# A change to a kernel

A Trainium2 kernel in raw Bass. Each change is traced through the code before it is run; then its result is given, and at the end why.

## The inputs

From the reference program:

~~~python
D_MODEL = 1024
BATCH = 1
SEQ = 4096
DEPTH = 1
CHUNK = 64
N_MIXERS = 4
HEAD_DIM = 64
W_MIX = D_MODEL
N_HEADS = W_MIX // HEAD_DIM
N_KV_HEADS = 4
KV_W = N_KV_HEADS * HEAD_DIM
SWA_WINDOW = 128
SWA_PREV_CHUNKS = SWA_WINDOW // CHUNK - 1
CHUNK_PREV = 8
REL_CLIP = 128
CONV_WIDTH = 3
N_MEM = 256
MEM_HEADS = 4
MEM_HEAD_DIM = 128
MEM_W = MEM_HEADS * MEM_HEAD_DIM
BRANCH_W = W_MIX + MEM_W
DECAY_LORA = 64
ICLR_LORA = 64
RWKV_HEADS = N_HEADS
RWKV_HEAD_DIM = HEAD_DIM
GN_EPS = 64e-5
NORM_EPS = 1e-6
NEG_INF = -1e30
P_A = 3 * W_MIX
P_B = W_MIX + 2 * KV_W
P_C = 3 * W_MIX
P_D = 3 * W_MIX + DECAY_LORA + ICLR_LORA
P_MIX = (P_A, P_B, P_C, P_D)
kernel_name = 'interleaved_chunk_causal_hybrid_trunk'
_drawn_inputs = setup_inputs
def setup_inputs(seed: int = 0) -> dict:
    key = jax.random.key(seed)
    ks = jax.random.split(key, 26)
    f32 = jnp.float32
    def nrm(k, shape, scale):
        return jax.random.normal(k, shape, f32) * scale
    n_a, n_b, n_c, n_d = _n_of(0), _n_of(1), _n_of(2), _n_of(3)
    extra = BRANCH_W + MEM_W
    return {
        'x': nrm(ks[0], (BATCH, SEQ, D_MODEL), 1.0),
        'mem': nrm(ks[1], (BATCH, N_MEM, D_MODEL), 1.0),
        'pre_norm': 1.0 + nrm(ks[2], (DEPTH, D_MODEL), 0.1),
        'post_norm': 1.0 + nrm(ks[3], (DEPTH, D_MODEL), 0.1),
        'mem_norm': 1.0 + nrm(ks[4], (DEPTH, D_MODEL), 0.1),
        'w_mem_kv': nrm(ks[5], (DEPTH, D_MODEL, 2 * MEM_W), D_MODEL ** -0.5),
        'w_out': nrm(ks[6], (DEPTH, BRANCH_W, D_MODEL), BRANCH_W ** -0.5),
        'w_in_a': nrm(ks[7], (n_a, D_MODEL, P_A + extra), D_MODEL ** -0.5),
        'conv_a': nrm(ks[8], (n_a, CONV_WIDTH, W_MIX), CONV_WIDTH ** -0.5),
        'w_in_b': nrm(ks[9], (n_b, D_MODEL, P_B + extra), D_MODEL ** -0.5),
        'sinks_b': nrm(ks[10], (n_b, N_HEADS), 1.0),
        'w_in_c': nrm(ks[11], (n_c, D_MODEL, P_C + extra), D_MODEL ** -0.5),
        'relbias_c': nrm(ks[12], (n_c, N_HEADS, 2 * REL_CLIP + 1), 0.5),
        'w_in_d': nrm(ks[13], (n_d, D_MODEL, P_D + extra), D_MODEL ** -0.5),
        'mu_d': jax.random.uniform(ks[14], (n_d, P_D), f32, 0.0, 1.0),
        'w0_d': jax.random.uniform(ks[15], (n_d, W_MIX), f32, -2.0, 4.0),
        'w2_d': nrm(ks[16], (n_d, DECAY_LORA, W_MIX), DECAY_LORA ** -0.5),
        'a0_d': nrm(ks[17], (n_d, W_MIX), 0.5),
        'a2_d': nrm(ks[18], (n_d, ICLR_LORA, W_MIX), ICLR_LORA ** -0.5),
        'kk_d': 0.85 + nrm(ks[19], (n_d, W_MIX), 0.1),
        'ka_d': 1.0 + nrm(ks[20], (n_d, W_MIX), 0.1),
        'rk_d': nrm(ks[21], (n_d, W_MIX), 0.1),
        'lnw_d': 1.0 + nrm(ks[22], (n_d, W_MIX), 0.1),
        'lnb_d': nrm(ks[23], (n_d, W_MIX), 0.02),
    }
def setup_inputs(seed=0):
    import zlib
    import numpy as np
    out = dict(_drawn_inputs(seed))
    spreads = {}
    factors = {'mem_norm': 7.083}
    for name, (base, spread) in spreads.items():
        noise = np.random.default_rng([zlib.crc32(name.encode()), seed]).standard_normal(out[name].shape)
        drawn = base * np.exp(spread * noise) if base else spread * noise
        out[name] = __import__('jax').numpy.asarray(drawn.astype(out[name].dtype))
    for name, factor in factors.items():
        out[name] = (out[name] * factor).astype(out[name].dtype)
    return out
~~~

## The kernel

This version passes the check below. Parts that the changes do not touch are left out, as marked.

~~~python
from contextlib import ExitStack
import concourse.bass as bass
from concourse import mybir
P = 128
D = 1024
SEQ = 4096
T = 512
NT = SEQ // T
SUB = T // P
KT = D // P
HK = KT // 2
CONV = 3
HALO = CONV - 1
MH = 4
HD = 128
NM = 256
MT = NM // P
BR = D + MH * HD
BT = BR // P
HALF = 512
EPS = 1e-6
SCALE = HD ** -0.5
MACROS = NT // 2
PAIRS = 20
# ... lines 25 to 33 stand in the diff
UNIT_OF = {}
KV_UNIT = {}
for _p in range(ALL_PAIRS):
# ... lines 37 to 47 left out
def count(kinds, p):
    return sum(KINDS[n % PAIRS] in kinds for n in range(p))
def trunk(nc, x, x_t, mem, in_gains, post_g, conv, w_in, w_kv, w_out, out):
# ... lines 51 to 55 left out
    with ExitStack() as ctx:
        base = -(-nc.sbuf_base // 64) * 64
        KB = 1024
        def at(name, offset, shape, dt=f32):
            return nc.alloc_sbuf_tensor_at(name, [P] + list(shape), dt, offset=base + offset)
        def sem(name):
            return ctx.enter_context(nc.semaphore(name))
# ... lines 63 to 85 stand in the diff
        ones = at("ones", C_AT, [P])
        ident = at("ident", C_AT + 512, [P])
# ... lines 88 to 90 left out
        eps = at("eps", C_AT + 1280, [1])
# ... lines 92 to 97 left out
        ysd = at("ysd", C_AT + 1504, [2])
# ... lines 99 to 117 left out
        pt_hi = at("pt_hi", X_AT + 20 * KB, [MT, T], f32r)
        pt_lo = at("pt_lo", X_AT + 24 * KB, [MT, T], f32r)
        mem_raw = at("mem_raw", Z_AT, [MH, T])
# ... lines 121 to 128 stand in the diff
        bank_a = [psum[:, 0, :], psum[:, 1, :]]
        bank_x = psum[:, 2, :]
        bank_b = psum[:, 3, :]
        token_sums = psum[:, 4, :]
# ... lines 133 to 138 left out
        q_kept = nc.dram_tensor("q_kept", [MACROS, MH, 2, P, T], f32, kind="Internal").ap()
        m_kept = nc.dram_tensor("m_kept", [MACROS, MH, 2, P, T], f32, kind="Internal").ap()
        g_kept = nc.dram_tensor("g_kept", [MACROS, KT, 2, P, T], f32, kind="Internal").ap()
        consts_set = sem("consts_set")
# ... lines 143 to 149 stand in the diff
        m_kept_dma = sem("m_kept_dma")
        g_kept_dma = sem("g_kept_dma")
        mem_dma = sem("mem_dma")
        kv_dma = sem("kv_dma")
        w_sum = sem("w_sum")
# ... lines 155 to 160 stand in the diff
        sd_done = sem("sd_done")
        rs_done = sem("rs_done")
        normed = sem("normed")
        t_made = sem("t_made")
        hop_hi_done = sem("hop_hi_done")
        hop_lo_done = sem("hop_lo_done")
# ... lines 167 to 169 left out
        c12_done = sem("c12_done")
        c22_done = sem("c22_done")
        c11_done = sem("c11_done")
        copied = sem("copied")
        silu_done = sem("silu_done")
        z_done = sem("z_done")
        halo_in = sem("halo_in")
        halo_out = sem("halo_out")
        tap2_done = sem("tap2_done")
        tap1_done = sem("tap1_done")
        tap0_done = sem("tap0_done")
        b_used = sem("b_used")
        gated = sem("gated")
# ... lines 183 to 220 left out
        block = ctx.enter_context(nc.Block())
        Y11, Y12 = x_in[:, 0, 0:HK, :], x_in[:, 1, 0:HK, :]
        Y21, Y22 = x_in[:, 0, HK:, :], x_in[:, 1, HK:, :]
        Y_OF = [Y11, Y12, Y12, Y22, Y11, Y21, Y21]
        def flat(ap):
# ... lines 226 to 246 stand in the diff
                             x_t[2 * m + tile][:, half * HK:(half + 1) * HK, :]).then_inc(x_dma[n], 16)
            def load_unit(u, kept):
                slot = u % SLOTS
                sp.wait_ge(unit_done, u - SLOTS + 1)
# ... lines 251 to 273 stand in the diff
                for i in range(PAIRS):
                    p = m * PAIRS + i
                    for r in range(PRODUCTS):
# ... lines 277 to 333 left out
        def _(pool):
# ... lines 335 to 343 left out
            def kept_as(kept, m, f):
                return kept[m, 2 * f:2 * f + 2].rearrange("f t p n -> p (f t) n")
            for p in range(ALL_PAIRS):
                m, i = divmod(p, PAIRS)
                kind = KINDS[i]
                if kind == "q":
                    pool.wait_ge(c12_done, p + 1)
# ... lines 351 to 363 stand in the diff
                if n >= 2:
                    pool.wait_ge(out_dma[n % 2], 16 * (n // 2))
                pool.dma_start(x_res[:, n % 2, :], x[n * P:(n + 1) * P, :]).then_inc(x_res_dma[n % 2], 16)
            pool.wait_ge(gated, 4 * 4 * MACROS)
            load_residual(0)
            load_residual(1)
            for n in range(NT * SUB):
                pool.wait_ge(y_final, 2 * n + 2)
                pool.dma_start(out[n * P:(n + 1) * P, :], x_res[:, n % 2, :]).then_inc(out_dma[n % 2], 16)
                if n + 2 < NT * SUB:
                    load_residual(n + 2)
            for n in range(2):
# ... lines 376 to 391 stand in the diff
                nc.scalar.activation(sums_of(tile)[:, 0:n], token_sums[:, 0:n], ACT.Sqrt, scale=1.0 / D,
                                     bias=eps[:]).then_inc(sd_done, 1)
            def build_hi(u, src):
                slot = u % SLOTS
                if u >= SLOTS:
                    act.wait_ge(unit_done, u - SLOTS + 1)
                    if u < UNITS0:
                        act.wait_ge(slot_kept[slot], 16 * (u // SLOTS))
                nc.scalar.activation(slots[:, slot, 0, :], src, ACT.Copy).then_inc(w_hi, 1)
# ... lines 401 to 407 stand in the diff
            def kv_hi(b, half):
                act.wait_ge(kv_dma, 16 * (b + 1))
                build_hi(KV_UNIT[b, half], raw_kv[:, half, :])
            def operand_hi(m, r):
# ... lines 412 to 424 stand in the diff
                    act.wait_ge(t_made, 4 * m + 4)
                nc.scalar.activation(hop_hi[:, r, :, :], Y_OF[r], ACT.Copy).then_inc(hop_hi_done, 1)
            def evacuate(p, r):
                m, i = divmod(p, PAIRS)
                kind, a = KINDS[i], bank_a[p % 2]
                if r in (R1, R5, R6, R4):
# ... lines 431 to 483 stand in the diff
                if b < MH:
                    if part == 0:
# ... lines 486 to 489 left out
                    nc.scalar.activation(v_t[:], kv_out, ACT.Copy).then_inc(v_copied, 1)
                else:
# ... lines 492 to 515 stand in the diff
                for r in range(PRODUCTS):
                    step = i * PRODUCTS + r
# ... lines 518 to 533 stand in the diff
                            k = step - 45
                            act.wait_ge(mem_dma, 16)
                            if k == 0:
# ... lines 537 to 543 stand in the diff
                        if step == 62:
                            act.wait_ge(normed, NT * KT + KT)
                            act.wait_ge(hop_lo_done, MACROS * PRODUCTS)
                            nc.scalar.activation(mem_hi[:], mem_in[:], ACT.Copy).then_inc(mem_hi_done, 1)
                    if p in KV_AFTER and r in (R5, R6):
# ... lines 549 to 559 stand in the diff
            def query(n):
# ... lines 561 to 633 left out
                    conv_split(step + 4)
# ... lines 635 to 643 stand in the diff
                dve.wait_ge(sd_done, tile + 1)
                dst = sums_of(tile)[:, 0:n]
                nc.vector.reciprocal(dst, dst).then_inc(rs_done, 1)
            def norm(tile, k):
                dve.wait_ge(rs_done, tile + 1)
                row = x_in[:, tile % 2, k, :]
                nc.vector.scalar_tensor_tensor(out=row, in0=row, scalar=gains[:, 0, k:k + 1], in1=sums_of(tile)[:],
# ... lines 651 to 660 stand in the diff
                    dve.wait_ge(t_made, 4 * m + 2)
                    dst, a, b = Y11, Y12, Y11
                else:
                    dve.wait_ge(hop_lo_done, m * PRODUCTS + R2 + 1)
                    dst, a, b = Y21, Y21, Y12
                nc.vector.tensor_tensor(dst, a, b, ALU.subtract).then_inc(t_made, 1)
            def operand_lo(m, r):
                dve.wait_ge(hop_hi_done, m * PRODUCTS + r + 1)
# ... lines 669 to 691 stand in the diff
                slot = u % SLOTS
                dve.wait_ge(w_hi, u + 1)
                nc.vector.tensor_tensor(slots[:, slot, 1, :], unit_source(p, r), slots[:, slot, 0, :].bitcast(f32),
                                        ALU.subtract).then_inc(w_lo, 1)
            def build(u):
                if u < UNITS0:
                    p, r = divmod(u + 1, PRODUCTS)
                    if r in (R5, R6, R3, R7) and u + 1 < UNITS0:
                        weight_sum(p, r)
                    unit_lo(u)
# ... lines 702 to 706 left out
            def keys_values(b):
                dve.wait_ge(kv_hi_done, b + 1)
                if b < MH:
                    nc.vector.tensor_tensor(k_lo[:, b, :], kv_out, k_hi[:, b, :].bitcast(f32),
                                            ALU.subtract).then_inc(kv_lo_done, 1)
                else:
# ... lines 713 to 784 stand in the diff
                elif r != R4:
                    dve.wait_ge({R3: c12_done, R7: c22_done, R2: c11_done}[r], p + 1)
                if kind == "u":
                    dst, done = zb[:, n, HALO:], z_done
                    if r == R4:
                        dve.wait_ge(copied, count("qc", p))
                else:
                    dst, done = mix[:, n, :], (b_used if kind == "b" else gated)
                    if kind == "b":
                        dve.wait_ge(tap0_done, 4 * group + n + 1)
                nc.vector.tensor_tensor(dst, src, dst, ALU.mult).then_inc(done, 1)
            def convolve(p, n):
                group = conv_group(p)
# ... lines 798 to 817 left out
                dst = mix[:, n, :]
                nc.vector.tensor_scalar(dst, z[:, 2:2 + T], w[:, 2:3], None, ALU.mult).then_inc(tap2_done, 1)
                dve.wait_ge(tap2_done, k + 1)
                nc.vector.scalar_tensor_tensor(out=dst, in0=z[:, 1:1 + T], scalar=w[:, 1:2], in1=dst,
                                               op0=ALU.mult, op1=ALU.add).then_inc(tap1_done, 1)
                dve.wait_ge(tap1_done, k + 1)
# ... lines 824 to 857 stand in the diff
            operand_lo(0, R4)
            for p in range(ALL_PAIRS):
                m, i = divmod(p, PAIRS)
                kind = KINDS[i]
                for r in range(PRODUCTS):
# ... lines 863 to 872 left out
                    if kind == "u" and r == R4:
                        convolve(p, 0)
                    if kind == "b" and r in (R1, R5, R6):
# ... lines 876 to 912 stand in the diff
                            inverse(NT, NM)
                        if 58 <= step < 62:
                            dve.wait_ge(rs_done, NT + 1)
# ... lines 916 to 920 left out
                        if step == 63:
                            dve.wait_ge(mem_hi_done, 1)
                            nc.vector.tensor_tensor(mem_lo[:], mem_in[:], mem_hi[:].bitcast(f32),
                                                    ALU.subtract).then_inc(mem_lo_done, 1)
                    if p in KV_AFTER and r in (R5, R6):
# ... lines 926 to 950 stand in the diff
                                        ALU.subtract).then_inc(wo_lo_done, 1)
            def query(n):
                dve.wait_ge(q_hi_done, n + 1)
                nc.vector.tensor_tensor(q_lo[:], q_raw[:], q_hi[:].bitcast(f32), ALU.subtract).then_inc(q_lo_done, 1)
# ... lines 955 to 1043 left out
        def _(pe):
            def product(dst, left, right, first, last):
                (a, b), (c, d) = left, right
# ... lines 1047 to 1056 stand in the diff
                return slots[:, u % SLOTS, 0, :], slots[:, u % SLOTS, 1, :]
            def unit_ready(u):
                if u in BUILT:
                    pe.wait_ge(w_lo, BUILT[u] + 1)
# ... lines 1061 to 1110 left out
            def turn_values(b):
                pe.wait_ge(v_copied, b - MH + 1)
                if b > MH:
                    pe.wait_ge(kv_lo_done, b)
                for a in range(MT):
# ... lines 1116 to 1134 stand in the diff
                    if p - 1 in KV_AFTER and r == R5 and KV_AFTER.index(p - 1) >= MH:
                        turn_values(KV_AFTER.index(p - 1))
# ... lines 1137 to 1190 left out
def kernel(**inputs):
# ... lines 1192 to 1194 left out
    w_in = np.asarray(inputs["w_in_a"])[0]
    w_out = np.asarray(inputs["w_out"])[0]
    w_kv = np.asarray(inputs["w_mem_kv"])[0]
    b_col, c_col, u_col, gate_col, q_col = 0, D, 2 * D, 3 * D, 3 * D + BR
# ... lines 1199 to 1208 stand in the diff
        "mem": np.asarray(inputs["mem"])[0].reshape(NM, KT, P).transpose(2, 1, 0),
        "in_gains": np.stack([np.asarray(inputs[g])[0].reshape(KT, P).T for g in ("pre_norm", "mem_norm")], axis=1),
# ... lines 1211 to 1217 left out
    arrays, args = {}, []
    for name, a in ins.items():
        arrays[f"in_{name}"] = np.ascontiguousarray(a)
        args.append(nc.dram_tensor(f"in_{name}", list(a.shape), mybir.dt.from_np(a.dtype), kind="ExternalInput").ap())
# ... lines 1222 to 1225 left out
~~~

## The check

Each version is built for the chip and then run in the instruction-level simulator with its race detector on. The run must end, and the outputs must be finite and agree with the reference within bounds. A version can fail by a data race, a semaphore race, a deadlock, NaN or inf, wrong values, a read of memory that it has not written, or a refusal by the build. The simulator fills memory that was never written with NaN and refuses most reads of bytes that still belong to an earlier tile.

## Change 1, to the kernel above

~~~diff
--- before.py
+++ after.py
@@ -25,9 +25,11 @@
 PRODUCTS = 7
 ALL_PAIRS = MACROS * PAIRS
 UNITS0 = PAIRS * PRODUCTS
-KINDS = ["q", "q", "m", "m"] + ["c", "u", "b", "g"] * 4
+KINDS = ["m", "m"] + ["c", "u", "b", "g"] * 4 + ["q", "q"]
+FIRST_C, FIRST_Q = 2, 18
 R1, R5, R6, R3, R7, R2, R4 = range(PRODUCTS)
-SLOTS = 6
+SLOTS = 4
+CHUNKS = 6
 UNIT = 2 * HALF
 KV_BLOCKS = 2 * MH
 KV_AFTER = [3 * PAIRS + 10 + b for b in range(KV_BLOCKS)]
@@ -63,23 +65,22 @@
         hop_hi = at("hop_hi", 0, [PRODUCTS, HK, T], f32r)
         hop_lo = at("hop_lo", 56 * KB, [PRODUCTS, HK, T], f32r)
         slots = at("slots", 112 * KB, [SLOTS, 2, HALF], f32r)
-        X_AT = 136 * KB
+        raws = at("raws", 128 * KB, [CHUNKS, HALF])
+        X_AT = 140 * KB
         x_in = at("x_in", X_AT, [2, KT, T])
-        raw_b = at("raw_b", X_AT + 24 * KB, [4, HALF])
-        Z_AT = 168 * KB
+        Z_AT = 172 * KB
         zb = at("zb", Z_AT, [4, HALO + T])
         M_AT = Z_AT + 4 * (HALO + T) * 4
         mix = at("mix", M_AT, [4, T])
-        raw_a = at("raw_a", M_AT, [4, HALF])
         U_AT = M_AT + 8 * KB
         s1 = at("s1", U_AT, [T])
         p5 = at("p5", U_AT + 2 * KB, [T])
         u2 = at("u2", U_AT + 4 * KB, [T])
-        ut = at("ut", U_AT + 6 * KB, [2, T])
-        st = at("st", U_AT + 10 * KB, [T])
-        Q_AT = U_AT + 12 * KB
+        st = at("st", U_AT + 6 * KB, [T])
+        Q_AT = U_AT + 8 * KB
         sqt = at("sqt", Q_AT, [2, T])
         acc = at("acc", Q_AT + 4 * KB, [T])
+        first_sq = at("first_sq", 56 * KB, [2, KT, T])
         S_AT = Q_AT + 6 * KB
         st_w = at("st_w", S_AT, [2, HALF])
         C_AT = S_AT + 4 * KB
@@ -121,8 +122,8 @@
         conv_raw = at("conv_raw", Z_AT + 8 * KB, [KT, P])
         q_raw = at("q_raw", Z_AT + 12 * KB, [T])
         m_raw = at("m_raw", Z_AT + 14 * KB, [T])
-        probs = at("probs", Z_AT + 16 * KB, [SUB, NM])
-        x_res = at("x_res", Z_AT + 20 * KB, [2, D])
+        probs = at("probs", 136 * KB, [SUB, NM])
+        x_res = at("x_res", Z_AT + 16 * KB, [2, D])
         junk = at("junk", Q_AT + 4 * KB, [T])
         post_gain = at("post_gain", S_AT, [D])
         psum = ctx.enter_context(nc.psum_tensor("banks", [P, 8, HALF], f32))
@@ -143,7 +144,7 @@
         small_dma = sem("small_dma")
         post_dma = sem("post_dma")
         x_dma = [sem(f"x_dma{n}") for n in range(4)]
-        raw_dma = sem("raw_dma")
+        raw_dma = [sem(f"raw_dma{n}") for n in range(CHUNKS)]
         slot_dma = [sem(f"slot_dma{n}") for n in range(SLOTS)]
         slot_kept = [sem(f"slot_kept{n}") for n in range(SLOTS)]
         q_kept_dma = sem("q_kept_dma")
@@ -155,6 +156,7 @@
         w_hi = sem("w_hi")
         w_lo = sem("w_lo")
         unit_done = sem("unit_done")
+        first_sq_done = sem("first_sq_done")
         sq_done = sem("sq_done")
         acc_done = sem("acc_done")
         sums_done = sem("sums_done")
@@ -226,21 +228,59 @@
             return ap.rearrange("p a b -> p (a b)")
         def sums_of(tile):
             return st if tile == 1 else acc
-        def raw_of(p):
-            return raw_a if p < 2 else raw_b
+        X11, X21, X22, X12 = range(4)
+        def raw(p, x):
+            return raws[:, (4 * p + x) % CHUNKS, :]
+        def raw_landed(eng, p, x):
+            n = 4 * p + x
+            eng.wait_ge(raw_dma[n % CHUNKS], 16 * (n // CHUNKS + 1))
         def unit_source(p, r):
-            raw = raw_of(p)
-            return [raw[:, 0, :], st_w[:, 0, :], st_w[:, 1, :], st_w[:, 0, :], st_w[:, 1, :], raw[:, 1, :], raw[:, 3, :]][r]
+            return [raw(p, X11), st_w[:, 0, :], st_w[:, 1, :], st_w[:, 0, :], st_w[:, 1, :], raw(p, X12), raw(p, X22)][r]
+        TEMP = {R3: u2, R7: p5, R2: s1}
+        OF = {R3: 1, R7: 3, R2: 0, R4: 2}
+        ORDER = {R3: 1, R7: 2, R2: 3, R4: 4}
+        def temp_free(eng, p, r):
+            kind = KINDS[p % PAIRS]
+            if kind in "qc":
+                eng.wait_ge({R3: c12_done, R7: c22_done, R2: c11_done}[r], p + 1)
+            elif kind == "m":
+                eng.wait_ge(silu_done, 4 * count("mg", p) + ORDER[r])
+            else:
+                eng.wait_ge({"u": z_done, "b": b_used, "g": gated}[kind], 4 * conv_group(p) + ORDER[r])
         def sums_before(p, r):
             return 4 * p + min(r, 4)
         def conv_group(p):
-            return (p // PAIRS) * 4 + (p % PAIRS - 4) // 4
+            return (p // PAIRS) * 4 + (p % PAIRS - FIRST_C) // 4
+        def added_before(tile):
+            return (tile - 2) * (KT - 1)
+        def zb_free(eng, p):
+            m, i = divmod(p, PAIRS)
+            if KINDS[i] == "q":
+                if i > FIRST_Q:
+                    eng.wait_ge(q_kept_dma, 16 * (2 * m + 1))
+                else:
+                    eng.wait_ge(tap0_done, 4 * 4 * (m + 1))
+                    eng.wait_ge(halo_out, 2 * 4 * (m + 1))
+            elif i > FIRST_C:
+                eng.wait_ge(tap0_done, 4 * conv_group(p))
+                eng.wait_ge(halo_out, 2 * conv_group(p))
+            elif m:
+                eng.wait_ge(q_kept_dma, 16 * 2 * m)
+        def normed_for(m, block):
+            return 2 * KT * m + (("11", "12", "22", "21") if m == 0 else ("11", "21", "12", "22")).index(block) * HK + HK
         def prefetch_steps(m):
             return (45, 55, 58), (66, 76, 79)
         @block.sync
         def _(sp):
-            def load_raw(p):
-                sp.dma_start(flat(raw_of(p)), w_in[p]).then_inc(raw_dma, 16)
+            def load_raw(p, x):
+                n = 4 * p + x
+                if n >= CHUNKS:
+                    q, y = divmod(n - CHUNKS, 4)
+                    if y in (X11, X21):
+                        sp.wait_ge(w_sum, sums_before(q, R7))
+                    else:
+                        sp.wait_ge(w_lo, q * PRODUCTS + (R2 if y == X12 else R4) + 1)
+                sp.dma_start(raw(p, x), w_in[p, x]).then_inc(raw_dma[n % CHUNKS], 16)
             def load_x(n, m):
                 tile, half = n % 2, n // 2
                 sp.dma_start(x_in[:, tile, half * HK:(half + 1) * HK, :],
@@ -251,23 +291,27 @@
                 sp.dma_start(flat(slots[:, slot, :, :].bitcast(f32)), w_split[kept]).then_inc(slot_dma[slot], 16)
             load_x(0, 0)
             load_x(2, 0)
-            load_raw(0)
+            load_raw(0, X11)
             load_x(1, 0)
+            load_raw(0, X21)
+            load_raw(0, X22)
             load_x(3, 0)
+            load_raw(0, X12)
             for u in range(UNITS0):
                 p, r = divmod(u, PRODUCTS)
                 slot = u % SLOTS
                 sp.wait_ge(w_lo, u + 1)
                 sp.dma_start(w_split[u], flat(slots[:, slot, :, :].bitcast(f32))).then_inc(slot_kept[slot], 16)
-                if r == R4 and p + 1 < PAIRS:
-                    if p + 1 == 2:
-                        sp.wait_ge(hop_lo_done, R3 + 1)
-                    load_raw(p + 1)
+                if r == R1 and p + 1 < PAIRS:
+                    load_raw(p + 1, X11)
+                    load_raw(p + 1, X21)
+                if r == R3 and p + 1 < PAIRS:
+                    load_raw(p + 1, X22)
+                    load_raw(p + 1, X12)
                 if (p, r) == (3, R4):
                     sp.wait_ge(hop_lo_done, PRODUCTS)
-                    for n in range(3):
+                    for n in range(4):
                         load_x(n, 1)
-            load_x(3, 1)
             for n in range(SLOTS):
                 sp.wait_ge(slot_kept[n], 16 * len(range(n, UNITS0, SLOTS)))
             for m in range(1, MACROS):
@@ -351,13 +395,13 @@
                     pool.wait_ge(c22_done, p + 1)
                     pool.wait_ge(c11_done, p + 1)
                     pool.wait_ge(copied, count("qc", p) + 1)
-                    pool.dma_start(kept_as(q_kept, m, i), zb[:, :, HALO:]).then_inc(q_kept_dma, 16)
+                    pool.dma_start(kept_as(q_kept, m, i - FIRST_Q), zb[:, :, HALO:]).then_inc(q_kept_dma, 16)
                 if kind == "m":
                     pool.wait_ge(silu_done, 4 * (count("mg", p) + 1))
-                    pool.dma_start(kept_as(m_kept, m, i - 2), mix[:]).then_inc(m_kept_dma, 16)
+                    pool.dma_start(kept_as(m_kept, m, i), mix[:]).then_inc(m_kept_dma, 16)
                 if kind == "g":
                     pool.wait_ge(gated, 4 * (count("g", p) + 1))
-                    pool.dma_start(kept_as(g_kept, m, (i - 4) // 4), mix[:]).then_inc(g_kept_dma, 16)
+                    pool.dma_start(kept_as(g_kept, m, (i - FIRST_C) // 4), mix[:]).then_inc(g_kept_dma, 16)
             pool.wait_ge(w_lo, UNITS0)
             pool.dma_start(post_gain[:], post_g).then_inc(post_dma, 16)
             def load_residual(n):
@@ -376,16 +420,19 @@
                 pool.wait_ge(out_dma[n], 16 * NT * SUB // 2)
         @block.scalar
         def _(act):
+            def first_squares(tile, k):
+                act.wait_ge(x_dma[tile + 2 * (k // HK)], 16)
+                nc.scalar.activation(first_sq[:, tile, k:k + 2, :], x_in[:, tile, k:k + 2, :],
+                                     ACT.Square).then_inc(first_sq_done, 1)
             def square(tile, k):
-                src = x_in[:, tile % 2, k, :] if tile < NT else None
+                src = x_in[:, tile % 2, k, :]
                 act.wait_ge(x_dma[tile % 2 + 2 * (k // HK)], 16 * (tile // 2 + 1))
                 if k == 0:
-                    if tile > 1:
-                        act.wait_ge(normed, tile * KT)
+                    act.wait_ge(normed, tile * KT)
                     nc.scalar.activation(sums_of(tile)[:], src, ACT.Square).then_inc(sq_done, 1)
                 else:
-                    if tile * (KT - 1) + k > 2:
-                        act.wait_ge(acc_done, tile * (KT - 1) + k - 2)
+                    if added_before(tile) + k > 2:
+                        act.wait_ge(acc_done, added_before(tile) + k - 2)
                     nc.scalar.activation(sqt[:, k % 2, :], src, ACT.Square).then_inc(sq_done, 1)
             def root(tile, n=T):
                 act.wait_ge(sums_done, tile + 1)
@@ -401,7 +448,7 @@
             def unit_hi(u):
                 p, r = divmod(u, PRODUCTS)
                 if r in (R1, R2, R4):
-                    act.wait_ge(raw_dma, 16 * (p + 1))
+                    raw_landed(act, p, {R1: X11, R2: X12, R4: X22}[r])
                 else:
                     act.wait_ge(w_sum, sums_before(p, r))
                 build_hi(u, unit_source(p, r))
@@ -412,13 +459,15 @@
                 if m:
                     act.wait_ge(unit_done, UNIT_OF[m * PAIRS - 1, r] + 1)
                 if r == R1:
-                    act.wait_ge(normed, m * 2 * KT + HK)
+                    act.wait_ge(normed, normed_for(m, "11"))
                 elif r == R5:
                     act.wait_ge(t_made, 4 * m + 1)
                 elif r == R6:
                     act.wait_ge(t_made, 4 * m + 2)
                 elif r == R3:
-                    act.wait_ge(normed, (m + 1) * 2 * KT)
+                    act.wait_ge(normed, normed_for(m, "22"))
+                elif r == R2:
+                    act.wait_ge(normed, normed_for(m, "21"))
                 elif r == R7:
                     act.wait_ge(t_made, 4 * m + 3)
                 elif r == R4:
@@ -431,53 +480,34 @@
                     act.wait_ge(unit_done, UNIT_OF[p, r] + 1)
                 if r == R1:
                     if p:
-                        act.wait_ge(c11_done, p)
+                        temp_free(act, p - 1, R2)
                     nc.scalar.activation(s1[:], a, ACT.Copy).then_inc(s1_done, 1)
                 elif r == R5:
                     if p:
-                        act.wait_ge(c22_done, p)
+                        temp_free(act, p - 1, R7)
                     nc.scalar.activation(p5[:], bank_x, ACT.Copy).then_inc(p5_done, 1)
                 elif r == R6:
                     if p:
-                        act.wait_ge(c12_done, p)
+                        temp_free(act, p - 1, R3)
                     nc.scalar.activation(u2[:], a, ACT.Copy).then_inc(u2_done, 1)
                 elif r == R4 and kind in "qc":
-                    if kind == "c":
-                        act.wait_ge(q_kept_dma, 16 * 2 * (m + 1))
-                        if conv_group(p):
-                            act.wait_ge(tap0_done, 4 * conv_group(p))
-                            act.wait_ge(halo_out, 2 * conv_group(p))
-                    elif i:
-                        act.wait_ge(q_kept_dma, 16 * (2 * m + 1))
-                    elif m:
-                        act.wait_ge(tap0_done, 4 * 4 * m)
-                        act.wait_ge(halo_out, 2 * 4 * m)
+                    zb_free(act, p)
                     nc.scalar.activation(zb[:, 2, HALO:], a, ACT.Copy).then_inc(copied, 1)
                 if kind in "mg" and r in (R3, R7, R2, R4):
-                    n = 4 * count("mg", p)
                     if kind == "m":
                         if r == R3:
-                            if i == 2 and m:
+                            if i:
+                                act.wait_ge(m_kept_dma, 16 * (2 * m + 1))
+                            elif m:
                                 act.wait_ge(g_kept_dma, 16 * 4 * m)
-                            elif i == 2:
-                                act.wait_ge(w_lo, 2 * PRODUCTS)
-                            else:
-                                act.wait_ge(m_kept_dma, 16 * (2 * m + 1))
-                    if r == R3:
-                        act.wait_ge(c12_done, p + 1)
-                        dst, src = (ut if kind == "g" else mix)[:, 0 if kind == "g" else 1, :], ut[:, 0, :]
-                    elif r == R7:
-                        act.wait_ge(c22_done, p + 1)
-                        dst, src = (ut if kind == "g" else mix)[:, 1 if kind == "g" else 3, :], ut[:, 1, :]
-                    elif r == R2:
-                        act.wait_ge(c11_done, p + 1)
-                        dst, src = (ut if kind == "g" else mix)[:, 0, :], ut[:, 0, :]
-                    elif kind == "g":
-                        if conv_group(p):
+                    if r == R4:
+                        if kind == "g" and conv_group(p):
                             act.wait_ge(gated, 4 * conv_group(p))
-                        dst, src = st[:], a
+                        dst, src = (st[:] if kind == "g" else mix[:, OF[r], :]), a
                     else:
-                        dst, src = mix[:, 2, :], a
+                        act.wait_ge({R3: c12_done, R7: c22_done, R2: c11_done}[r], p + 1)
+                        src = TEMP[r][:]
+                        dst = src if kind == "g" else mix[:, OF[r], :]
                     nc.scalar.activation(dst, src, ACT.Silu).then_inc(silu_done, 1)
             def keys_values(b, part):
                 act.wait_ge(unit_done, KV_UNIT[b, 1] + 1)
@@ -492,24 +522,22 @@
                     act.wait_ge(v_turned_done, b - MH + 1)
                     nc.scalar.activation(v_hi[:, :, (b - MH) * HD:(b - MH + 1) * HD],
                                          v_turned.rearrange("p (a d) -> p a d", a=MT), ACT.Copy).then_inc(kv_hi_done, 1)
-            for k in range(KT):
-                square(0, k)
+            act.wait_ge(consts_set, 5)
+            nc.scalar.activation(ysd[:, 0:1], eps[:], ACT.Sqrt)
+            for k in range(0, KT, 2):
+                first_squares(0, k)
+            root(0)
             unit_hi(0)
-            act.wait_ge(consts_set, 5)
-            root(0)
-            for k in range(KT):
-                square(1, k)
+            for k in range(0, KT, 2):
+                first_squares(1, k)
+            root(1)
             operand_hi(0, R1)
             unit_hi(1)
-            root(1)
+            operand_hi(0, R5)
             unit_hi(2)
-            operand_hi(0, R5)
+            operand_hi(0, R6)
             unit_hi(3)
-            operand_hi(0, R6)
-            unit_hi(4)
-            operand_hi(0, R3)
-            unit_hi(5)
-            for r in (R7, R2, R4):
+            for r in (R3, R7, R2, R4):
                 operand_hi(0, r)
             for p in range(ALL_PAIRS):
                 m, i = divmod(p, PAIRS)
@@ -518,16 +546,14 @@
                     evacuate(p, r)
                     if m == 0 and step + SLOTS < UNITS0:
                         unit_hi(step + SLOTS)
-                    if m == 0 and step >= UNITS0 - HK:
-                        square(3, step - UNITS0 + KT)
-                    if m and m + 1 < MACROS and i == PAIRS - 1:
+                    if m + 1 < MACROS and i == PAIRS - 1:
                         operand_hi(m + 1, r)
                     if m + 1 < MACROS:
                         for half, (squares, sums, norms) in enumerate(prefetch_steps(m)):
                             tile = 2 * (m + 1) + half
-                            if 0 <= step - squares < (HK if m == 0 and half else KT):
+                            if 0 <= step - squares < KT:
                                 square(tile, step - squares)
-                            if step == sums + 1 and not (m == 0 and half):
+                            if step == sums + 1:
                                 root(tile)
                     else:
                         if 45 <= step < 45 + KT:
@@ -537,7 +563,7 @@
                                 act.wait_ge(normed, NT * KT)
                                 nc.scalar.activation(acc[:, 0:NM], mem_in[:, k, :], ACT.Square).then_inc(sq_done, 1)
                             else:
-                                act.wait_ge(acc_done, NT * (KT - 1) + k - 2)
+                                act.wait_ge(acc_done, added_before(NT) + k - 2)
                                 nc.scalar.activation(sqt[:, k % 2, 0:NM], mem_in[:, k, :], ACT.Square).then_inc(sq_done, 1)
                         if step == 56:
                             root(NT, NM)
@@ -549,11 +575,6 @@
                         kv_hi(KV_AFTER.index(p), r - R5)
                     if p - 1 in KV_AFTER and r in (R1, R6):
                         keys_values(KV_AFTER.index(p - 1), (r == R6) * 1)
-                if p == PAIRS - 1:
-                    operand_hi(1, R1)
-                    root(3)
-                    for r in (R5, R6, R3, R7, R2, R4):
-                        operand_hi(1, r)
             def wo_split(k):
                 act.wait_ge(wo_dma[k % 4], 16 * (k // 4 + 1))
                 nc.scalar.activation(wo_hi[:, k, :], wo_raw[:, k % 4, :], ACT.Copy).then_inc(wo_hi_done, 1)
@@ -635,9 +656,9 @@
         @block.vector
         def _(dve):
             def add_square(tile, k, n=T):
-                dve.wait_ge(sq_done, tile * KT + k + 1)
+                dve.wait_ge(sq_done, (tile - 2) * KT + k + 1)
                 if k > 1:
-                    dve.wait_ge(acc_done, tile * (KT - 1) + k - 1)
+                    dve.wait_ge(acc_done, added_before(tile) + k - 1)
                 dst = sums_of(tile)[:, 0:n]
                 nc.vector.tensor_tensor(dst, sqt[:, k % 2, 0:n], dst, ALU.add).then_inc(acc_done, 1)
             def inverse(tile, n=T):
@@ -651,10 +672,10 @@
                                                op0=ALU.mult, op1=ALU.mult).then_inc(normed, 1)
             def token_sum(m, n):
                 if n == 0:
-                    dve.wait_ge(normed, m * 2 * KT + KT + HK)
+                    dve.wait_ge(normed, normed_for(m, "12"))
                     dst, a, b = Y12, Y12, Y11
                 elif n == 1:
-                    dve.wait_ge(normed, (m + 1) * 2 * KT)
+                    dve.wait_ge(normed, normed_for(m, "22"))
                     dve.wait_ge(hop_lo_done, m * PRODUCTS + R5 + 1)
                     dst, a, b = Y12, Y22, Y12
                 elif n == 2:
@@ -669,23 +690,25 @@
                 nc.vector.tensor_tensor(hop_lo[:, r, :, :], Y_OF[r], hop_hi[:, r, :, :].bitcast(f32),
                                         ALU.subtract).then_inc(hop_lo_done, 1)
             def weight_sum(p, r):
-                raw = raw_of(p)
-                dve.wait_ge(raw_dma, 16 * (p + 1))
                 u = p * PRODUCTS + r
                 if r == R5:
+                    raw_landed(dve, p, X21)
+                    raw_landed(dve, p, X22)
                     if p:
                         dve.wait_ge(w_lo, u - R5 - PRODUCTS + R3 + 1)
-                    args = st_w[:, 0, :], raw[:, 2, :], raw[:, 3, :], ALU.add
+                    args = st_w[:, 0, :], raw(p, X21), raw(p, X22), ALU.add
                 elif r == R6:
+                    raw_landed(dve, p, X11)
                     dve.wait_ge(w_sum, sums_before(p, R5))
-                    args = st_w[:, 1, :], st_w[:, 0, :], raw[:, 0, :], ALU.subtract
+                    args = st_w[:, 1, :], st_w[:, 0, :], raw(p, X11), ALU.subtract
                 elif r == R3:
+                    raw_landed(dve, p, X12)
                     dve.wait_ge(w_lo, u - R3 + R5 + 1)
                     dve.wait_ge(w_sum, sums_before(p, R6))
-                    args = st_w[:, 0, :], raw[:, 1, :], st_w[:, 1, :], ALU.subtract
+                    args = st_w[:, 0, :], raw(p, X12), st_w[:, 1, :], ALU.subtract
                 else:
                     dve.wait_ge(w_lo, u - R7 + R6 + 1)
-                    args = st_w[:, 1, :], raw[:, 0, :], raw[:, 2, :], ALU.subtract
+                    args = st_w[:, 1, :], raw(p, X11), raw(p, X21), ALU.subtract
                 nc.vector.tensor_tensor(*args).then_inc(w_sum, 1)
             def unit_lo(u):
                 p, r = divmod(u, PRODUCTS)
@@ -713,72 +736,35 @@
                     cols = slice((b - MH) * HD, (b - MH + 1) * HD)
                     nc.vector.tensor_tensor(v_lo[:, :, cols], v_turned.rearrange("p (a d) -> p a d", a=MT),
                                             v_hi[:, :, cols].bitcast(f32), ALU.subtract).then_inc(kv_lo_done, 1)
-            OF = {R3: 1, R7: 3, R2: 0, R4: 2}
-            ORDER = {R3: 1, R7: 2, R2: 3, R4: 4}
             def add(p, r):
                 m, i = divmod(p, PAIRS)
                 kind = KINDS[i]
-                n = OF[r]
                 dve.wait_ge(unit_done, UNIT_OF[p, r] + 1)
                 if r == R3:
                     dve.wait_ge(u2_done, p + 1)
-                    src, other, done = bank_x, u2, c12_done
+                    src, done = bank_x, c12_done
                 elif r == R7:
                     dve.wait_ge(p5_done, p + 1)
-                    src, other, done = bank_a[p % 2], p5, c22_done
+                    src, done = bank_a[p % 2], c22_done
                 else:
                     dve.wait_ge(s1_done, p + 1)
-                    src, other, done = bank_b, s1, c11_done
+                    src, done = bank_b, c11_done
+                dst = TEMP[r][:]
                 if kind in "qc":
                     if r == R3:
-                        if kind == "c":
-                            dve.wait_ge(q_kept_dma, 16 * 2 * (m + 1))
-                        elif i:
-                            dve.wait_ge(q_kept_dma, 16 * (2 * m + 1))
-                        if conv_group(p) and kind == "c":
-                            dve.wait_ge(tap0_done, 4 * conv_group(p))
-                            dve.wait_ge(halo_out, 2 * conv_group(p))
-                        elif m and not i:
-                            dve.wait_ge(tap0_done, 4 * 4 * m)
-                            dve.wait_ge(halo_out, 2 * 4 * m)
-                    dst = zb[:, n, HALO:]
-                else:
-                    slot = 1 if r == R7 else 0
-                    dst = ut[:, slot, :]
-                    if kind == "m" or (KINDS[i - 1] == "m" and r != R2):
-                        done_before = 4 * count("mg", p) + ({R3: -1, R7: -2, R2: 1}[r])
-                        if done_before > 0:
-                            dve.wait_ge(silu_done, done_before)
-                    group = conv_group(p)
-                    if kind == "u":
-                        if r == R2:
-                            dve.wait_ge(z_done, 4 * group + 1)
-                        elif group and r == R3:
-                            dve.wait_ge(gated, 4 * group)
-                    if kind == "b":
-                        if r == R2:
-                            dve.wait_ge(b_used, 4 * group + 1)
-                        else:
-                            dve.wait_ge(z_done, 4 * group + (3 if r == R3 else 2))
-                    if kind == "g":
-                        if r == R2:
-                            dve.wait_ge(gated, 4 * group + 1)
-                        else:
-                            dve.wait_ge(b_used, 4 * group + (3 if r == R3 else 2))
-                nc.vector.tensor_tensor(dst, src, other[:], ALU.add).then_inc(done, 1)
+                        zb_free(dve, p)
+                    dst = zb[:, OF[r], HALO:]
+                nc.vector.tensor_tensor(dst, src, TEMP[r][:], ALU.add).then_inc(done, 1)
             def use(p, r):
                 m, i = divmod(p, PAIRS)
                 kind, n, group = KINDS[i], OF[r], conv_group(p)
-                if kind not in "ubg":
-                    return
-                k = 4 * group + ORDER[r]
-                if r == R4 and kind != "g":
+                if r != R4:
+                    src = TEMP[r][:]
+                elif kind == "g":
+                    src = st[:]
+                else:
                     dve.wait_ge(unit_done, UNIT_OF[p, R4] + 1)
                     src = bank_a[p % 2]
-                elif r == R4:
-                    src = st[:]
-                else:
-                    src = ut[:, 1 if r == R7 else 0, :]
                 if kind == "g":
                     dve.wait_ge(silu_done, 4 * count("mg", p) + ORDER[r])
                     dve.wait_ge(b_used, 4 * group + ORDER[r])
@@ -824,34 +810,28 @@
                 dve.wait_ge(halo_in, k + 1)
                 nc.vector.scalar_tensor_tensor(out=dst, in0=z[:, 0:T], scalar=w[:, 0:1], in1=dst,
                                                op0=ALU.mult, op1=ALU.add).then_inc(tap0_done, 1)
-            for k in range(1, KT):
-                add_square(0, k)
             dve.wait_ge(small_dma, 32)
-            build(0)
             inverse(0)
             for k in range(HK):
                 norm(0, k)
-            for k in range(1, KT):
-                add_square(1, k)
+            build(0)
+            inverse(1)
             operand_lo(0, R1)
-            build(1)
-            for k in range(HK, KT):
-                norm(0, k)
-            inverse(1)
             for k in range(HK):
                 norm(1, k)
             token_sum(0, 0)
+            build(1)
             for k in range(HK, KT):
                 norm(1, k)
-            build(2)
             operand_lo(0, R5)
             token_sum(0, 1)
-            build(3)
+            build(2)
             operand_lo(0, R6)
             token_sum(0, 2)
-            build(4)
+            build(3)
             operand_lo(0, R3)
-            build(5)
+            for k in range(HK, KT):
+                norm(0, k)
             operand_lo(0, R7)
             operand_lo(0, R2)
             token_sum(0, 3)
@@ -876,37 +856,30 @@
                         convolve(p, r - R1 + 1)
                     if m == 0:
                         build(step + SLOTS)
-                    if m == 0 and step > UNITS0 - HK:
-                        add_square(3, step - UNITS0 + KT - 1)
-                    if m and m + 1 < MACROS and i == PAIRS - 1:
+                    if m + 1 < MACROS and i == PAIRS - 1:
                         if r:
                             operand_lo(m + 1, r - 1)
-                        if r == R6:
-                            token_sum(m + 1, 1)
-                        if r == R3:
-                            token_sum(m + 1, 2)
-                        if r == R4:
-                            token_sum(m + 1, 3)
-                    if m > 1 and i == 0 and r == R1:
+                        if r in (R6, R3, R4):
+                            token_sum(m + 1, {R6: 1, R3: 2, R4: 3}[r])
+                    if m and i == 0 and r == R1:
                         operand_lo(m, R4)
                     if m + 1 < MACROS:
                         for half, (squares, sums, norms) in enumerate(prefetch_steps(m)):
                             tile = 2 * (m + 1) + half
-                            if 0 < step - 1 - squares < (HK if m == 0 and half else KT):
+                            if 0 < step - 1 - squares < KT:
                                 add_square(tile, step - 1 - squares)
-                            if not (m == 0 and half):
-                                if step == sums + 2:
-                                    inverse(tile)
-                                if 0 <= step - norms < KT:
-                                    norm(tile, step - norms)
-                        if step == 92 and m:
+                            if step == sums + 2:
+                                inverse(tile)
+                            if 0 <= step - norms < KT:
+                                norm(tile, step - norms)
+                        if step == 92:
                             token_sum(m + 1, 0)
                     else:
                         if 45 < step - 1 < 45 + KT:
                             k = step - 1 - 45
-                            dve.wait_ge(sq_done, NT * KT + k + 1)
+                            dve.wait_ge(sq_done, (NT - 2) * KT + k + 1)
                             if k > 1:
-                                dve.wait_ge(acc_done, NT * (KT - 1) + k - 1)
+                                dve.wait_ge(acc_done, added_before(NT) + k - 1)
                             nc.vector.tensor_tensor(acc[:, 0:NM], sqt[:, k % 2, 0:NM], acc[:, 0:NM],
                                                     ALU.add).then_inc(acc_done, 1)
                         if step == 57:
@@ -926,25 +899,6 @@
                         kv_lo(KV_AFTER.index(p), r - R5)
                     if p - 1 in KV_AFTER and r == R3:
                         keys_values(KV_AFTER.index(p - 1))
-                if p == PAIRS - 1:
-                    add_square(3, KT - 1)
-                    operand_lo(1, R1)
-                    inverse(3)
-                    for k in range(HK):
-                        norm(3, k)
-                    token_sum(1, 0)
-                    for k in range(HK, KT):
-                        norm(3, k)
-                    operand_lo(1, R5)
-                    token_sum(1, 1)
-                    operand_lo(1, R6)
-                    token_sum(1, 2)
-                    operand_lo(1, R3)
-                    operand_lo(1, R7)
-                    operand_lo(1, R2)
-                    token_sum(1, 3)
-                    operand_lo(1, R4)
-            use(ALL_PAIRS - 1, R4)
             def wo_split(k):
                 dve.wait_ge(wo_hi_done, k + 1)
                 nc.vector.tensor_tensor(wo_lo[:, k, :], wo_raw[:, k % 4, :], wo_hi[:, k, :].bitcast(f32),
@@ -1047,10 +1001,17 @@
                 nc.tensor.matmul(dst, a, c, start=first, stop=False, skip_group_check=True)
                 nc.tensor.matmul(dst, a, d, start=False, stop=False, skip_group_check=True)
                 return nc.tensor.matmul(dst, b, c, start=False, stop=last, skip_group_check=True)
-            def sum_tokens(tile, n=T):
-                pe.wait_ge(acc_done, (tile + 1) * (KT - 1))
+            def sum_first(tile):
                 if tile:
                     pe.wait_ge(sd_done, tile)
+                for k in range(KT):
+                    if k % 2 == 0:
+                        pe.wait_ge(first_sq_done, tile * HK + k // 2 + 1)
+                    op = nc.tensor.matmul(token_sums, ones[:], first_sq[:, tile, k, :], start=k == 0, stop=k == KT - 1)
+                op.then_inc(sums_done, 1)
+            def sum_tokens(tile, n=T):
+                pe.wait_ge(acc_done, added_before(tile + 1))
+                pe.wait_ge(sd_done, tile)
                 nc.tensor.matmul(token_sums[:, 0:n], ones[:], sums_of(tile)[:, 0:n], start=True,
                                  stop=True).then_inc(sums_done, 1)
             def unit(u):
@@ -1116,19 +1077,16 @@
                     op = nc.tensor.transpose(v_turned[:, a * HD:(a + 1) * HD], v_t[:, a * P:(a + 1) * P], ident[:])
                 op.then_inc(v_turned_done, 1)
             pe.wait_ge(consts_set, 5)
-            sum_tokens(0)
+            sum_first(0)
+            sum_first(1)
             for p in range(ALL_PAIRS):
                 m, i = divmod(p, PAIRS)
                 for r in range(PRODUCTS):
                     step = i * PRODUCTS + r
                     multiply(p, r)
-                    if p == 0 and r == R1:
-                        sum_tokens(1)
-                    if p == PAIRS and r == R1:
-                        sum_tokens(3)
                     if m + 1 < MACROS:
                         for half, (squares, sums, norms) in enumerate(prefetch_steps(m)):
-                            if step == sums and not (m == 0 and half):
+                            if step == sums:
                                 sum_tokens(2 * (m + 1) + half)
                     elif step == 55:
                         sum_tokens(NT, NM)
@@ -1199,10 +1157,12 @@
     def columns(w, col):
         return w[:, col:col + P].reshape(2, HK, P, P).transpose(2, 0, 1, 3).reshape(P, 2, HALF)
     def pair(col):
-        return np.stack([columns(w_in, col), columns(w_in, col + P)], axis=1).reshape(P, 4 * HALF)
-    cols = [q_col, q_col + 2 * P, gate_col + D, gate_col + D + 2 * P]
+        first, second = columns(w_in, col), columns(w_in, col + P)
+        return np.stack([first[:, 0], second[:, 0], second[:, 1], first[:, 1]])
+    cols = [gate_col + D, gate_col + D + 2 * P]
     for j in range(0, KT, 2):
         cols += [c + j * P for c in (c_col, u_col, b_col, gate_col)]
+    cols += [q_col, q_col + 2 * P]
     ins = {
         "x": np.asarray(inputs["x"])[0],
         "x_t": np.asarray(inputs["x"])[0].reshape(NT, T, KT, P).transpose(0, 3, 2, 1),
~~~

### Trace

1. Hunks in order.
- KINDS: m m first, q q last; SLOTS 6→4; CHUNKS=6.
- Layout: raws at 128 KB, X_AT 140 KB, Z_AT 172 KB, `ut` dropped, first_sq at 56 KB. probs goes to 136 KB and x_res to Z_AT+16 KB.
- Semaphores: raw_dma per chunk, first_sq_done.
- Helpers: raw, TEMP, temp_free, zb_free, normed_for, added_before.
- sync: chunked raw loads, four x loads.
- gpsimd: kept indices shifted.
- scalar: first_squares, in-place temporaries, macro-1 special case gone.
- vector: in-place add/use, new prologue, tail gone.
- tensor: sum_first.
- host: pair order and column order.

2. Space. slots 4·4 KB = 112–128 KB; raws 6·2 KB = 128–140; x_in 32 KB = 140–172. zb takes 4·514·4 = 8224 bytes, so mix is Z+8224..Z+16416, U_AT = Z+16416 and Q_AT = Z+24608. C_AT comes to 172+8+8+8+6+4 = 206 KB + 32, and the old sum 168+8+8+12+6+4 is the same, so nothing grew.

3. Raw chunks. Does the host order match? X11, X21, X22, X12 are first0, second0, second1, first1. R5 is X21+X22, R3 uses X12, R7 is X11−X21, as before. Reuse: load (1,X22) is n=6, chunk 0, old (0,X11), and waits `w_sum` ≥ 4, the R7 sum, its last reader. Load (2,X11), n=8, reuses (0,X22) and waits w_lo ≥ 7; it is issued at u=7 after w_lo ≥ 8. Middle: (2,X22), n=10, frees (1,X11) with w_sum ≥ 8, reached in build(10) before unit_lo(10), and sync stands at u=10. Each chunk has its own semaphore with target 16·(n//6+1). No cycle.

4. Prologue. first_sq (56–88 KB) lies over hop_lo. `operand_lo(0, R1)` follows `inverse(1)`, which waits sd_done ≥ 2, hence sums_done ≥ 2, hence both sum_first groups are complete. Tile 1's PSUM write waits `sd_done, tile`, so root(0) has read token_sums. x_in is normalized in place only after sd_done, after the squares. Closed.

5. Normed counts. Vector order gives 4 ("11"), 8 ("12"), 12 ("22"), 16 ("21"), matching the m=0 tuple. Build/operand interleave: build(0) makes sum R5, scalar's unit_hi(1) needs w_sum 1; build(1) makes R6 for unit_hi(2), which precedes operand_hi R6, which needs t_made 2 from token_sum(0,1). token_sum(0,1) needs hop_lo 2, already issued. build(3) needs unit_hi(3), w_sum 3, made by build(2). R7 needs t_made 3, made before build(3). R2 needs 16, made by the last norms. The prologue advances.

6. Steady state. unit_hi(s+4) waits unit_done ≥ s+1 and slot_kept 16·(u//4); both are produced without that unit. weight_sum for u=s+4 sits in build(s+3), one step earlier. At s=135, u=139 is the last on the scalar side.

7. Macro 1 prefetch. x loads follow hop_lo_done ≥ 7, after all macro-0 readers of x_in. square(2,0) waits normed ≥ 16, square(3,0) 24. added_before(2)=0 and added_before(3)=7; sum_tokens(2) waits 7, sum_tokens(7) waits 42. The memory tile's sq_done base is 6·8 = 48. At i=19, operand_hi(1,r) waits unit_done of pair 19, and operand_lo(1,R4) runs at the next pair's R1, before the R4 multiply needs it. Counts agree.

8. In-place temporaries. Do s1, p5, u2 get overwritten early? evacuate waits `temp_free(act, p - 1, ...)`: c-counts for q/c, silu_done for m, z_done/b_used/gated for u/b/g, with ORDER 1..4. These are the consumers' own increments. st: gated ≥ 4·group before a new Silu, and norms of tile 1 are behind operand_hi's normed waits.
The guard `if kind not in "ubg"` is gone from use; the calls at 863–872 are left out, so nothing is taken from that, nor about who runs the last g's R4 use. `gated` ≥ 64 still needs it; pairs 78 and 79 follow.

9. zb. First q (i=18) waits tap0_done 16(m+1) and halo_out 8(m+1); second waits q_kept 16(2m+1); the next macro's first c waits 16·2m. Closed. m writes mix after g_kept 16·4m, or m_kept 16(2m+1) for i=1.

10. probs at 136–140 KB lies on chunks 4 and 5, whose last readers are in macro 0; the code that writes probs is left out.

11. x_res. It is [2, D] fp32, 8192 bytes: Z+16384..Z+24576. mix runs to Z+16416, so x_res[:,0,0:8] is mix[:,3,504:512], 32 bytes on every partition. The old place, Z+20480, began above mix. s1, p5, u2 and st are covered as well.
Are their readers ordered before `load_residual(0)`? The gpsimd loop's last pair, 79, waits c12, c22 and c11 at 80 and copied at 24, so s1, p5 and u2 are finished; `gated` 64 covers st and the vector writes of mix.

12. The remaining reader of mix is the last `pool.dma_start(kept_as(g_kept, m, (i - FIRST_C) // 4), mix[:]).then_inc(g_kept_dma, 16)`, at p=77. After it gpsimd waits c12/c22/c11/copied for 78 and 79, w_lo ≥ 140, gated ≥ 64, then writes x_res[:,0,:]. For n=0 the out_dma wait is skipped. No gpsimd wait names g_kept_dma.
Could another engine carry it? `copied` and c12 at pairs 78/79 come behind zb_free: tap0_done, halo_out, q_kept_dma. The printed g_kept_dma wait in evacuate is for the next macro's first m, so it reaches only 16·12 in macro 3. The final 16 increments are not passed to gpsimd by any printed line.

13. Does the queue order them? Both DMAs are issued from gpsimd. The Trainium skill, in DMA: Bandwidth & Descriptors, says descriptors of one queue on one engine start in order but are pipelined, that nothing orders DMAs across the 16 engines, and that the completion semaphore is the ordering an author has. It does say a later descriptor's completion implies that earlier reads ended, on one engine. This read is split by its 3-D source differently from nothing certain, so that clause does not supply a semaphore edge. Correction: both sides have 128 partitions outermost, though the kept destination view also starts with p, so the engines may coincide; in practice two pairs of work separate the accesses. The edge is nevertheless missing for a race detector.

14. Weighing. Rings, slots, counters and prologue close. The missing order between the last g_kept read of mix[:,3,504:512] and the write of x_res[:,0,0:8] is present on every schedule. The remaining doubt is whether the detector credits same-queue order for a read followed by a write, plus the unseen calls of use. The forecast is a data race reported on those 32 bytes.

Verdict before the run: it fails with a data race (chance of passing: 36 in 100).

### Result

The version passed the check. It also gave the right result on a Trainium2 chip.

## Why change 1 passed

A near version failed with a data race:

~~~text
PsumBankConflict: PSUM bank conflict (core 0): Activation READ(banks) and the earlier DVE READ(banks) both use PSUM bank 1, partitions 0-31, and nothing orders them: the earlier instruction is DVE instruction #1140 and engine Activation is only synchronized with DVE instructions through #1138.
Prior Instruction I-7663 : DVE TensorTensor wait:S[unit_done]>=576 out=[dt.float32@mix_55_set+1024:[[2048, 128], [1, 512]]] in=[dt.float32@banks_set+512:[[4096, 128], [1, 512]], dt.float32@mix_55_set+1024:[[2048, 128], [1, 512]]] op=AluOpType.mult  update:S[gated]++1
[cut]
~~~

From that version to this one:

~~~diff
--- before.py
+++ after.py
@@ -900,5 +900,4 @@
                     if p - 1 in KV_AFTER and r == R3:
                         keys_values(KV_AFTER.index(p - 1))
-            use(ALL_PAIRS - 1, R4)
             def wo_split(k):
                 dve.wait_ge(wo_hi_done, k + 1)
~~~

Reordering `KINDS` is where this could most easily have broken. Pair 79, the last, was a "g" and is now a "q". The same change deletes `if kind not in "ubg": return` from `use`, so no kind test inside `use` stops a "q".

The near version still ends its vector loop with `use(ALL_PAIRS - 1, R4)`. With kind "q" that call takes the branch `src = bank_a[p % 2]`, which is bank 1, and multiplies it into `mix[:, 2, :]`, counting `gated`. The message shows this instruction: input `banks_set+512`, output `mix_55_set+1024`, update `gated`. Its Activation partner is not printed; likely it is `nc.scalar.activation(zb[:, 2, HALO:], a, ACT.Copy)`, the R4 copy of pair 79. Both wait for the PE's `unit_done`, and nothing orders them against each other.

The rule comes from the message and the PSUM skill page: two engines may not access one bank and quadrant at once, reads included.

Deleting the tail call leaves the scalar copy as the R4 reader in the printed lines. In the kernel before the change the call was sound: pair 79 was a "g", whose R4 source is `st`, not a bank. The chip run also passed.

The trace in hindsight. The forecast was wrong. Steps 11 to 14 counted a real overlap: `x_res[:,0,0:8]` lies on `mix[:,3,504:512]`, 32 bytes. Step 14 then took the absence of a printed semaphore wait for a reportable race.

Step 13 set aside the DMA page's statement that, within one queue of one engine, when a later descriptor completes an earlier one has finished reading. Here a read comes first and a write follows, both issued by gpsimd, and by that step's own correction both put 128 partitions outermost. That weakens the fault, and the run reported none. Step 12 named `q_kept_dma` without following it. `zb_free` for pair 79 waits for 112, which includes the copy of pair 78, issued by gpsimd after the last `g_kept` copy, and gpsimd waits for the resulting `c12_done` of 80 before `load_residual(0)`. By the DMA page a completion increment lands only after every earlier write from that engine, so if both copies use the same engines this printed chain orders the accesses, and step 14's missing order on every schedule was too strong. Whether the detector credits queue order, this chain or an unprinted wait is not shown.

Step 8 noticed that the guard had gone, yet no step followed the deleted `use(ALL_PAIRS - 1, R4)`. Setting it beside `+ ["q", "q"]` shows pair 79 is a "q", so the call had to go with the guard. Step 8's remark that the last `gated` counts still need a caller concerns the "g" at pair 77, which that deleted call would not have served.

To carry over. When a schedule is reordered and a kind guard is dropped, check every call with a fixed position, such as one after the loop, for the kind it now gets and the PSUM bank it then reads. For a read followed by a write from the same DMA queue, weigh the DMA page's rule on finished reads before calling a missing semaphore a race.
